# A change to a kernel

A Trainium2 kernel in Tile. Each change is traced through the code before it is run; then its result is given, and at the end why.

## The inputs

From the reference program:

~~~python
D_MODEL = 1024
BATCH = 1
SEQ = 1024
DEPTH = 1
D_MIX = D_MODEL
D_GM = D_MIX // 4
D_RG = D_MIX // 2
D_FT = D_MIX - D_GM - D_RG
GM_HEADS = 4
GM_HEAD_DIM = D_GM // GM_HEADS
GM_CHUNK = 128
RG_HEADS = 8
RG_HEAD_DIM = D_RG // RG_HEADS
RG_CONV = 4
RG_CONV_LEFT = 2
RG_C = 8.0
FT_GROUPS = 4
FT_GROUP_DIM = D_FT // FT_GROUPS
D_FF = 4 * D_MODEL
D_IN = 2 * D_GM + 2 * D_RG + D_FT
SPLITS = (D_GM, 2 * D_GM, 2 * D_GM + D_RG, 2 * D_GM + 2 * D_RG)
EPS = 1e-6
kernel_name = "hybrid_gmlp_rglru_fnet_encoder"
_drawn_inputs = setup_inputs
def setup_inputs(seed: int = 0) -> dict:
    key = jax.random.key(seed)
    ks = jax.random.split(key, 26)
    f32 = jnp.float32
    def nrm(k, shape, scale):
        return jax.random.normal(k, shape, f32) * scale
    def gain(k, shape):
        return 1.0 + 0.05 * jax.random.normal(k, shape, f32)
    u = jax.random.uniform(ks[17], (DEPTH, 2, RG_HEADS, RG_HEAD_DIM), f32, minval=0.9, maxval=0.999)
    a_base = u ** (1.0 / RG_C)
    rg_lam = jnp.log(a_base) - jnp.log1p(-a_base)
    return {
        "x": nrm(ks[0], (BATCH, SEQ, D_MODEL), 1.0),
        "c": nrm(ks[1], (BATCH, D_MODEL), 1.0),
        "w_ada": nrm(ks[2], (DEPTH, D_MODEL, 6 * D_MODEL), 0.5 * D_MODEL ** -0.5),
        "b_ada": nrm(ks[3], (DEPTH, 6 * D_MODEL), 0.01),
        "g_pre_mix": gain(ks[4], (DEPTH, D_MODEL)),
        "g_post_mix": gain(ks[5], (DEPTH, D_MODEL)),
        "w_in": nrm(ks[6], (DEPTH, D_MODEL, D_IN), D_MODEL ** -0.5),
        "gm_ln_g": gain(ks[7], (DEPTH, D_GM)),
        "gm_ln_b": nrm(ks[8], (DEPTH, D_GM), 0.01),
        "gm_w_s": nrm(ks[9], (DEPTH, GM_HEADS, GM_CHUNK, GM_CHUNK), GM_CHUNK ** -0.5),
        "gm_b_s": gain(ks[10], (DEPTH, GM_HEADS, GM_CHUNK)),
        "rg_conv_w": nrm(ks[11], (DEPTH, RG_CONV, D_RG), RG_CONV ** -0.5),
        "rg_conv_b": nrm(ks[12], (DEPTH, D_RG), 0.01),
        "rg_w_a": nrm(ks[13], (DEPTH, 2, RG_HEADS, RG_HEAD_DIM, RG_HEAD_DIM), RG_HEAD_DIM ** -0.5),
        "rg_b_a": nrm(ks[14], (DEPTH, 2, RG_HEADS, RG_HEAD_DIM), 0.01),
        "rg_w_x": nrm(ks[15], (DEPTH, 2, RG_HEADS, RG_HEAD_DIM, RG_HEAD_DIM), RG_HEAD_DIM ** -0.5),
        "rg_b_x": nrm(ks[16], (DEPTH, 2, RG_HEADS, RG_HEAD_DIM), 0.01),
        "rg_lam": rg_lam,
        "ft_w": nrm(ks[18], (DEPTH, FT_GROUPS, FT_GROUP_DIM, FT_GROUP_DIM), FT_GROUP_DIM ** -0.5),
        "ft_b": nrm(ks[19], (DEPTH, FT_GROUPS, FT_GROUP_DIM), 0.01),
        "g_mix_out": gain(ks[20], (DEPTH, D_MIX)),
        "w_out": nrm(ks[21], (DEPTH, D_MIX, D_MODEL), D_MIX ** -0.5),
        "g_pre_ff": gain(ks[22], (DEPTH, D_MODEL)),
        "g_post_ff": gain(ks[23], (DEPTH, D_MODEL)),
        "w_ff1": nrm(ks[24], (DEPTH, D_MODEL, D_FF), D_MODEL ** -0.5),
        "w_ff2": nrm(ks[25], (DEPTH, D_FF, D_MODEL), D_FF ** -0.5),
    }
def setup_inputs(seed=0):
    import zlib
    import numpy as np
    out = dict(_drawn_inputs(seed))
    spreads = {}
    factors = {'b_ada': 3.545,
     'g_pre_mix': 3.517,
     'g_post_mix': 3.531,
     'gm_ln_g': 33.548,
     'gm_ln_b': 64.0,
     'gm_b_s': 33.654,
     'rg_conv_b': 8.0,
     'rg_b_a': 64.0,
     'rg_b_x': 63.607,
     'ft_b': 39.466,
     'g_mix_out': 3.935,
     'g_pre_ff': 3.621,
     'g_post_ff': 3.984}
    for name, (base, spread) in spreads.items():
        noise = np.random.default_rng([zlib.crc32(name.encode()), seed]).standard_normal(out[name].shape)
        drawn = base * np.exp(spread * noise) if base else spread * noise
        out[name] = __import__('jax').numpy.asarray(drawn.astype(out[name].dtype))
    for name, factor in factors.items():
        out[name] = (out[name] * factor).astype(out[name].dtype)
    return out
~~~

## The kernel

This version passes the check below. Parts that the changes do not touch are left out, as marked.

~~~python
from contextlib import nullcontext
import concourse.bass as bass
import concourse.tile as tile
from concourse import mybir
from concourse._compat import with_exitstack
F32 = mybir.dt.float32
F32R = mybir.dt.float32r
AF = mybir.ActivationFunctionType
ALU = mybir.AluOpType
PSUM = bass.MemoryType.PSUM
MUL, ADD, SUB = ALU.mult, ALU.add, ALU.subtract
WARM = (1, 1, 2)
XL = 1
WP = ()
WF = True
CG = 8
FILL = False
D = 1024
S = 1024
DFF = 4096
NK = 8
EPS = 1e-6
HALF = ((0, 512), (512, 1024))
PV = {}
_n = 0
for _name, _w in (("b_ada", 48), ("g_pre_mix", 8), ("g_post_mix", 8), ("g_pre_ff", 8), ("g_post_ff", 8),
                  ("g_mix_out", 8), ("conv_w", 16), ("conv_b", 4), ("b_a", 8), ("b_x", 8), ("lam", 8),
                  ("ft_b", 2), ("ln_g", 2), ("ln_b", 2)):
    PV[_name] = (_n, _w)
    _n += _w
NPV = _n
@with_exitstack
def trunk(ctx, tc, xT, c, pv, ident, w_ada, w_k, w_in, w_v, gates, k1, k2, k3, gmft, w_out, w_ff1, w_ff2, out):
    nc = tc.nc
    const = ctx.enter_context(tc.tile_pool(name="const", bufs=1))
    pool = ctx.enter_context(tc.tile_pool(name="pool", bufs=21))
    psum = ctx.enter_context(tc.tile_pool(name="psum", bufs=8, space=PSUM))
    dram = ctx.enter_context(tc.tile_pool(name="dram", bufs=1, space=bass.MemoryType.DRAM))
    V, A, G, T = nc.vector, nc.scalar, nc.gpsimd, nc.tensor
    def tt(name, dt=F32, n=1024):
        return pool.tile([128, n], dt, tag="t", name=name)
    def th(name, dt=F32, n=512):
        return pool.tile([128, n], dt, tag="h", name=name, bufs=8)
    def pb(name="pb"):
        return psum.tile([128, 512], F32, tag="b", name=name)
    def pa(name="pa"):
        return [pb(name), pb(name)]
    def act2(out, ps, func, **kw):
        for h, (a, b) in enumerate(HALF):
            A.activation(out=out[:, a:b], in_=ps[h], func=func, **kw)
    def ctile(name, n, dt=F32, bufs=1):
        return const.tile([128, n], dt, name=name, tag=name, bufs=bufs)
    pvt = ctile("pvt", NPV)
    idt = ctile("idt", 128)
    ones = ctile("ones", 128)
    eps = ctile("eps", 1)
    mod = ctile("mod", 48)
    ab = ctile("ab", 56)
    sp = ctile("sp", 64)
    HL = const.tile([128, 8, 2, 1024], F32R, name="HL", tag="HL")
    big = const.tile([128, 8, 1024], F32, name="big", tag="big")
    x1d = dram.tile([8, 128, 1024], F32, name="x1d", tag="x1d")
    a1, b1, a2, b2, g1, g2, bp1 = (ab[:, i * 8:i * 8 + 8] for i in range(7))
    def col(name, i, n=1):
        a = PV[name][0] + i
        return pvt[:, a:a + n]
    clock = [0.0]
    tasks = []
    busy = [False]
    class Task:
        def __init__(self, gen, delay):
            self.gen, self.at, self.done = gen, clock[0] + delay, False
            tasks.append(self)
        def step(self):
            busy[0] = True
            try:
                self.at = clock[0] + (next(self.gen) or 0.0)
            except StopIteration:
                self.done = True
                tasks.remove(self)
            busy[0] = False
    def spawn(gen, delay=0.0):
        return Task(gen, delay)
    def pump():
        if busy[0]:
            return
        n = 0
        while n < 64:
            due = [t for t in tasks if t.at <= clock[0]]
            if not due:
                return
            min(due, key=lambda t: t.at).step()
            n += 1
    def join(*ts):
        for t in ts:
            while not t.done:
                t.step()
    pe = [None]
    def behind():
        return tc.issue_after(pe[0]) if pe[0] is not None else nullcontext()
    def mm(o, w, x, start, stop, more=False):
        pe[0] = T.matmul(o, w, x, start=start, stop=stop, skip_group_check=more).ins
        n = 1
        for d in o.shape[1:]:
            n *= d
        clock[0] += n / 2400.0 * (4 if w.dtype == F32 else 1)
    def mm3(outs, wh, wl, xs, start, stop, more=False):
        n = len(outs)
        for i in range(n):
            mm(outs[i], wh, xs[i][0], start, False, more)
        for i in range(n):
            mm(outs[i], wh, xs[i][1], False, False, more)
        for i in range(n):
            mm(outs[i], wl, xs[i][0], False, stop, more)
        pump()
    ld = [None]
    def load(src, n=1024, name="raw", tag="r"):
        r = pool.tile([128, n], F32, tag=tag, name=name, bufs={"r": 4}.get(tag))
        ld[0] = nc.sync.dma_start(out=r, in_=src).ins
        return r
    def split(src, n=1024, hi=None, lo=None, eng=None):
        hi = tt("hi", F32R, n) if hi is None else hi
        lo = tt("lo", F32R, n) if lo is None else lo
        A.copy(hi, src)
        (eng or V).tensor_tensor(out=lo, in0=src, in1=hi, op=SUB)
        return hi, lo
    wlist = []
    for m in (0, 1, 4, 5):
        wlist.append((("in", m), w_in[m], G))
    for i in range(2):
        wlist.append((("v", i), w_v[i], G))
    for m in (6, 7):
        wlist.append((("in", m), w_in[m], G))
    KO = (6, 7, 0, 1, 2, 3, 4, 5)
    for k in KO:
        wlist.append((("out", k), w_out[k], G))
    for f in range(4):
        wlist.append((("1", f), w_ff1[f], V))
    for b in (0, 1):
        for f in (2 * b, 2 * b + 1):
            wlist.append((("2", f), w_ff2[f], V))
    for f in (30, 31):
        wlist.append((("2", f), w_ff2[f], V))
    windex = {key: i for i, (key, _, _) in enumerate(wlist)}
    wtile, wpos = {}, [0]
    def prep_to(i):
        while wpos[0] <= min(i, len(wlist) - 1):
            key, src, eng = wlist[wpos[0]]
            wtile[key] = split(load(src, tag="r"), eng=eng)
            wpos[0] += 1
    def want(key, ahead=2):
        prep_to(windex[key] + ahead)
        return wtile[key]
    def hx(k, a, b):
        return HL[:, k, 0, a:b], HL[:, k, 1, a:b]
    def rstd(ss, n, dst, w=512, rs=None, warm=(0, 0)):
        c = w // 128
        rs = dst if rs is None else rs
        with behind():
            for i in range(warm[0]):
                mm(dst, zero[:, 0:128], cond[:, 0:512], i == 0, False)
            for i in range(c):
                mm(rs[:, i:i + 1], ss[:, i * 128:(i + 1) * 128], ones[:, 0:1], True, True)
            for i in range(warm[0], warm[0] + warm[1]):
                mm(dst, zero[:, 0:128], cond[:, 0:512], i == 0, False)
        sd = ctile("sd", 8, bufs=4)
        dg = th("dg")
        A.activation(out=sd[:, 0:c], in_=rs[:, 0:c], func=AF.Sqrt, scale=1.0 / n, bias=eps)
        with vafter():
            V.reciprocal(sd[:, 4:4 + c], sd[:, 0:c])
        dgi = V.tensor_tensor(out=dg[:, 0:w].rearrange("p (i j) -> p i j", i=c),
                              in0=idt.unsqueeze(1).to_broadcast([128, c, 128]),
                              in1=sd[:, 4:4 + c].unsqueeze(2).to_broadcast([128, c, 128]), op=MUL)
        vlast[0] = dgi.ins if vlast[0] is not None else None
        yield 2.6
        with behind():
            mm(dst[:, 0:w], ones, dg[:, 0:w], sum(warm) == 0, True)
    vlast = [None]
    def vnext(inst):
        vlast[0] = inst.ins
        return inst
    def vafter():
        return tc.issue_after(vlast[0]) if vlast[0] is not None else nullcontext()
    def run(gen):
        for _ in gen:
            pass
    crow = pool.tile([1, 1024], F32, tag="t", name="crow")
    nc.sync.dma_start(out=crow, in_=c)
    nc.sync.dma_start(out=pvt, in_=pv)
    G.memset(ones, 1.0)
    zero = th("zero")
    G.memset(zero, 0.0)
    def load_x(hh, m):
        a, b = HALF[hh]
        nc.sync.dma_start(out=big[:, m:m + 2, a:b], in_=xT[m:m + 2, :, a:b].rearrange("m p s -> p m s"))
    for m in range(0, 8, 2):
        load_x(0, m)
        if m == 0:
            nc.sync.dma_start(out=idt, in_=ident)
    cond = tt("cond")
    cps = pa("cb")
    for h, (a, b) in enumerate(HALF):
        mm(cps[h], ones[0:1, :], crow[:, a:b], True, True)
        th0 = A.activation(out=cond[:, a:b], in_=cps[h], func=AF.Tanh, scale=0.5)
        V.scalar_tensor_tensor(out=cond[:, a:b], in0=cond[:, a:b], scalar=1.0, in1=cps[h], op0=ADD, op1=MUL)
    ssl, ssa = [None], [None]
    def xsum(hh, m, ss, eng):
        a, b = HALF[hh]
        for k in (m, m + 1):
            if k == 0:
                A.activation(out=ss, in_=big[:, k, a:b], func=AF.Square)
                continue
            sq = th("sq")
            ssa[0] = A.activation(out=sq, in_=big[:, k, a:b], func=AF.Square).ins
            ssl[0] = eng.tensor_tensor(out=ss, in0=ss, in1=sq, op=ADD).ins
    wr, ar, wka, wkb = {}, {}, {}, {}
    def stage_load(k):
        if k > 0 and WF:
            wr[k] = load(w_k[k], 768, "wkr", "r")
        ar[k] = (load(w_ada[8 + k], tag="t"), load(w_ada[k], tag="t"))
        if k == 0 or not WF:
            wr[k] = load(w_k[k], 768, "wkr", "r")
    def dot_a(k, r1):
        V.scalar_tensor_tensor(out=r1, in0=r1, scalar=0.5, in1=cond, op0=MUL, op1=MUL,
                               accum_out=mod[:, 8 + k:9 + k])
        vnext(V.scalar_tensor_tensor(out=a1[:, k:k + 1], in0=mod[:, 8 + k:9 + k], scalar=bp1[:, k:k + 1],
                                     in1=col("g_pre_mix", k), op0=ADD, op1=MUL))
    def dot_b(k, r0):
        if k > 0:
            G.tensor_tensor(out=r0, in0=r0, in1=cond, op=MUL)
            A.activation(out=r0, in_=r0, func=AF.Copy, scale=0.5, accum_out=mod[:, k:k + 1])
        else:
            V.scalar_tensor_tensor(out=r0, in0=r0, scalar=0.5, in1=cond, op0=MUL, op1=MUL, accum_out=mod[:, 0:1])
        vnext(V.tensor_scalar(out=b1[:, k:k + 1], in0=mod[:, k:k + 1], scalar1=col("b_ada", k), scalar2=None, op0=ADD))
    def stage_w(k):
        WKE = G if k in WP else V
        raw = wr.pop(k)
        if k % 2 == 0:
            wka[k // 2] = tt("wka", F32R)
        wa, wb = wka[k // 2], tt("wkb", F32R)
        o = (k % 2) * 512
        split(raw[:, 0:256], 256, wa[:, o:o + 256], wa[:, o + 256:o + 512])
        split(raw[:, 256:768], 512, wb[:, 0:512], wb[:, 512:1024], WKE)
        wkb[k] = wb
    def stage_mod(k):
        r1, r0 = ar.pop(k)
        dot_a(k, r1)
        stage_w(k)
        dot_b(k, r0)
        vlast[0] = None
    hv = []
    def stage_h(k, hh, rx):
        a, b = HALF[hh]
        xk = big[:, k, a:b]
        hv.append(V.scalar_tensor_tensor(out=xk, in0=xk, scalar=a1[:, k:k + 1], in1=rx[hh], op0=MUL, op1=MUL).ins)
        A.activation(out=HL[:, k, 0, a:b], in_=xk, func=AF.Identity, bias=b1[:, k:k + 1])
        V.scalar_tensor_tensor(out=HL[:, k, 1, a:b], in0=xk, scalar=b1[:, k:k + 1], in1=HL[:, k, 0, a:b],
                               op0=ADD, op1=SUB)
    def kw(k, m):
        if m < 2:
            o = (k % 2) * 512 + m * 128
            return wka[k // 2][:, o:o + 128], wka[k // 2][:, o + 256:o + 384]
        o = (m - 2) * 128
        return wkb[k][:, o:o + 128], wkb[k][:, o + 512:o + 640]
    def stage_mm(k, hh, ps, ms):
        for m in ms:
            mm3([ps[m]], *kw(k, m), [hx(k, *HALF[hh])], k == 0 and not (m == 0 and hh == 0 and WARM[2] > 0), k == 7)
    stage_load(0)
    stage_load(1)
    rx = pa("rx")
    ss0 = th("ss")
    for m in range(0, 8, 2):
        xsum(0, m, ss0, V)
    with tc.issue_after(ssa[0]):
        A.activation(out=eps, in_=zero[:, 0:1], func=AF.Sqrt)
    G.tensor_scalar(out=eps, in0=eps, scalar1=0.0, scalar2=EPS, op0=MUL, op1=ADD)
    V.tensor_scalar(out=bp1, in0=col("b_ada", 8, 8), scalar1=1.0, scalar2=None, op0=ADD)
    r1, r0 = ar.pop(0)
    with tc.issue_after(ssl[0]):
        dot_a(0, r1)
    run(rstd(ss0, D, rx[0], rs=pb("rs"), warm=WARM[0:2]))
    ps = [pb("zk%d" % i) for i in range(6)]
    for i in range(WARM[2]):
        mm(ps[0], zero[:, 0:128], cond[:, 0:512], i == 0, False)
    with vafter():
        dot_b(0, r0)
    with vafter():
        stage_h(0, 0, rx)
    vlast[0] = None
    stage_w(0)
    stage_load(2)
    stage_mod(1)
    vlast[0] = None
    ss1 = th("ss")
    def evac_z(m, ps, hh, eng):
        a, b = HALF[hh]
        src = ps[m]
        if eng is A:
            A.copy(big[:, 2 + m, a:b], src)
        else:
            V.tensor_copy(big[:, 2 + m, a:b], src)
    for k in range(8):
        stage_mm(k, 0, ps, range(6))
        if k + 1 < 8:
            stage_h(k + 1, 0, rx)
        if k + 3 < 8:
            stage_load(k + 3)
        if XL <= k < XL + 4:
            load_x(1, 2 * (k - XL))
        if k + 2 < 8:
            stage_mod(k + 2)
        if XL < k <= XL + 4:
            xsum(1, 2 * (k - XL) - 2, ss1, V)
        if k == max(6, XL + 4):
            run(rstd(ss1, D, rx[1]))
    def consts():
        lam = col("lam", 0, 8)
        V.tensor_scalar(out=s0, in0=lam, scalar1=-1.0, scalar2=None, op0=MUL)
        V.tensor_tensor(out=s1, in0=lam, in1=s0, op=ALU.max)
        A.activation(out=s2, in_=s1, func=AF.Exp, scale=-1.0)
        with tc.issue_after(hv[CG]):
            V.tensor_scalar(out=s1, in0=s2, scalar1=2.0, scalar2=None, op0=ADD)
        V.reciprocal(s1, s1)
        V.tensor_tensor(out=s1, in0=s1, in1=s2, op=MUL)
        V.tensor_tensor(out=s2, in0=s1, in1=s1, op=MUL)
        V.tensor_scalar(out=s3, in0=s2, scalar1=2.0 / 19, scalar2=2.0 / 17, op0=MUL, op1=ADD)
        for q in (15, 13, 11, 9, 7, 5, 3, 1):
            V.tensor_tensor(out=s3, in0=s3, in1=s2, op=MUL)
            V.tensor_scalar(out=s3, in0=s3, scalar1=2.0 / q, scalar2=None, op0=ADD)
        V.tensor_tensor(out=s3, in0=s3, in1=s1, op=MUL)
        V.tensor_scalar(out=s0, in0=s0, scalar1=0.0, scalar2=None, op0=ALU.max)
        V.tensor_tensor(out=s3, in0=s3, in1=s0, op=ADD)
        V.tensor_scalar(out=m4, in0=s3, scalar1=-4.0, scalar2=None, op0=MUL)
        V.tensor_scalar(out=p2, in0=s3, scalar1=2.0, scalar2=None, op0=MUL)
        V.tensor_scalar(out=bah, in0=col("b_a", 0, 8), scalar1=0.5, scalar2=None, op0=MUL)
        V.tensor_scalar(out=bxh, in0=col("b_x", 0, 8), scalar1=0.5, scalar2=None, op0=MUL)
    s0, s1, s2, s3 = (sp[:, i * 8:i * 8 + 8] for i in range(4))
    m4, p2, bah, bxh = (sp[:, i * 8:i * 8 + 8] for i in range(4, 8))
    evac_z(0, ps, 0, A)
    stage_h(0, 1, rx)
    evac_z(1, ps, 0, V)
    evac_z(2, ps, 0, A)
    evac_z(3, ps, 0, V)
    stage_h(1, 1, rx)
    evac_z(4, ps, 0, A)
    evac_z(5, ps, 0, V)
    consts()
    ps = [pb("zk0"), pb("zk1")]
    for k in range(8):
        stage_mm(k, 1, ps, (0, 1))
        if k + 2 < 8:
            stage_h(k + 2, 1, rx)
    evac_z(0, ps, 1, A)
    evac_z(1, ps, 1, V)
    def ada(blk):
        r = load(w_ada[blk], tag="r")
        V.scalar_tensor_tensor(out=r, in0=r, scalar=0.5, in1=cond, op0=MUL, op1=MUL,
                               accum_out=mod[:, blk:blk + 1])
    def vec(dst, blk, gname, one):
        V.tensor_tensor(out=dst, in0=mod[:, blk:blk + 8], in1=col("b_ada", blk, 8), op=ADD)
        if one:
            V.tensor_scalar(out=dst, in0=dst, scalar1=1.0, scalar2=None, op0=ADD)
        if gname:
            V.tensor_tensor(out=dst, in0=dst, in1=col(gname, 0, 8), op=MUL)
    def ada_all():
        for blk in range(16, 48):
            ada(blk)
            yield 2.6
        vec(g1, 16, "g_post_mix", False)
        vec(b2, 24, None, False)
        vec(a2, 32, "g_pre_ff", True)
        vec(g2, 40, "g_post_ff", False)
    def z_mm(m, halves=(0, 1), p=None, ahead=2):
        wh, wl = want(("in", m), ahead)
        p = pa("z") if p is None else p
        for k in range(8):
            cs = slice(k * 128, k * 128 + 128)
            mm3([p[h] for h in halves], wh[:, cs], wl[:, cs],
                [hx(k, *HALF[h]) for h in halves], k == 0, k == 7)
        return p
    xr_t, xs_t = {}, {}
    def conv(t):
        z = big[:, 2 + t, :]
        xr = tt("xr")
        V.tensor_scalar(out=xr, in0=z, scalar1=col("conv_w", 8 + t), scalar2=col("conv_b", t), op0=MUL, op1=ADD)
        for k, (o0, o1, i0, i1) in ((0, (2, 1024, 0, 1022)), (1, (1, 1024, 0, 1023)), (3, (0, 1023, 1, 1024))):
            V.scalar_tensor_tensor(out=xr[:, o0:o1], in0=z[:, i0:i1], scalar=col("conv_w", k * 4 + t),
                                   in1=xr[:, o0:o1], op0=MUL, op1=ADD)
            yield 0.9
        xr_t[t] = xr
        xs_t[t] = split(xr)
    gs_t = {}
    def gate_w(t):
        gr = load(gates[t], 512, "graw")
        gs = tt("gs", F32R)
        split(gr, 512, gs[:, 0:512], gs[:, 512:1024])
        gs_t[t] = gs
    def rg(t):
        gs = gs_t.pop(t)
        xh, xl = xs_t.pop(t)
        xr = xr_t.pop(t)
        st = []
        for d in range(2):
            i = d * 4 + t
            ti, av = big[:, 2 + t, :] if d == 0 else tt("ti"), tt("av")
            pp = []
            for j in range(2):
                o = (d * 2 + j) * 128
                p = pa("gz")
                mm3(p, gs[:, o:o + 128], gs[:, 512 + o:640 + o],
                    [(xh[:, a:b], xl[:, a:b]) for a, b in HALF], True, True)
                pp.append(p)
                yield 0.1
            for h, (a, b) in enumerate(HALF):
                A.activation(out=pp[0][h], in_=pp[0][h], func=AF.Tanh, scale=0.5, bias=bah[:, i:i + 1])
            for h, (a, b) in enumerate(HALF):
                A.activation(out=ti[:, a:b], in_=pp[1][h], func=AF.Tanh, scale=0.5, bias=bxh[:, i:i + 1])
            for h, (a, b) in enumerate(HALF):
                A.activation(out=av[:, a:b], in_=pp[0][h], func=AF.Exp, scale=m4[:, i:i + 1], bias=m4[:, i:i + 1])
            for h, (a, b) in enumerate(HALF):
                last = A.activation(out=pp[0][h], in_=pp[0][h], func=AF.Tanh, scale=p2[:, i:i + 1],
                                    bias=p2[:, i:i + 1])
            V.scalar_tensor_tensor(out=ti, in0=ti, scalar=1.0, in1=xr, op0=ADD, op1=MUL)
            V.scalar_tensor_tensor(out=ti, in0=av, scalar=1.0, in1=ti, op0=ADD, op1=MUL)
            st.append((pp[0], ti, av))
            yield 2.5
        with tc.issue_after(last.ins):
            for d in range(2):
                for h in range(2):
                    A.activation(out=st[d][0][h], in_=st[d][0][h], func=AF.Sqrt, scale=0.25)
        yield 1.0
        for d in range(2):
            sq, ti, av = st[d]
            for h, (a, b) in enumerate(HALF):
                V.tensor_tensor(out=ti[:, a:b], in0=ti[:, a:b], in1=sq[h], op=MUL)
            if d == 0:
                V.tensor_tensor_scan(ti, av, ti, 0.0, op0=MUL, op1=ADD)
            else:
                V.tensor_tensor_scan(ti[:, ::-1], av[:, ::-1], ti[:, ::-1], 0.0, op0=MUL, op1=ADD)
            yield 1.2
        G.tensor_tensor(out=st[0][1], in0=st[0][1], in1=st[1][1], op=ADD)
    def norm_group(ks, n):
        for h, (a, b) in enumerate(HALF):
            s = th("gss")
            for j, k in enumerate(ks):
                if j == 0:
                    A.activation(out=s, in_=big[:, k, a:b], func=AF.Square)
                else:
                    q = th("gsq")
                    A.activation(out=q, in_=big[:, k, a:b], func=AF.Square)
                    V.tensor_tensor(out=s, in0=s, in1=q, op=ADD)
            yield 2.0
            rp = pb("grs")
            yield from rstd(s, n, rp)
            for k in ks:
                yk = big[:, k, a:b]
                V.scalar_tensor_tensor(out=yk, in0=yk, scalar=col("g_mix_out", k), in1=rp, op0=MUL, op1=MUL)
            yield 0.8
    def ysplit(k, hh):
        a, b = HALF[hh]
        split(big[:, k, a:b], 512, HL[:, k, 0, a:b], HL[:, k, 1, a:b])
    vs = []
    def v_mm(i):
        wv = [want(("v", j)) for j in range(2)]
        vs.append(tt("vs"))
        p = pa("vp")
        for n in range(4):
            o = p[n // 2][:, (n % 2) * 256:(n % 2) * 256 + 256]
            s = (i * 4 + n) * 128
            for k in range(8):
                xh, xl = hx(k, s, s + 128)
                wh, wl = (w[:, (k % 4) * 256:(k % 4) * 256 + 256] for w in wv[k // 4])
                mm(o, xh, wh, k == 0, False)
                mm(o, xh, wl, False, False)
                mm(o, xl, wh, False, k == 7)
                pump()
        act2(vs[i], p, AF.Gelu_apprx_tanh)
    kt = {}
    def ft_fold(t):
        z = big[:, 6 + t, :]
        P = tt("pq")
        G.tensor_copy(P[:, 0:513:512], z[:, 0:513:512])
        G.tensor_tensor(out=P[:, 1:512], in0=z[:, 1:512], in1=z[:, 1023:512:-1], op=ADD)
        G.tensor_tensor(out=P[:, 513:1024], in0=z[:, 1:512], in1=z[:, 1023:512:-1], op=SUB)
        q = P[:, 512:1024]
        F = tt("fo")
        G.tensor_tensor(out=F[:, 0:256], in0=P[:, 0:256], in1=P[:, 512:256:-1], op=ADD)
        G.tensor_tensor(out=F[:, 256:512], in0=P[:, 0:256], in1=P[:, 512:256:-1], op=SUB)
        G.memset(F[:, 512:513], 0.0)
        G.tensor_tensor(out=F[:, 513:768], in0=q[:, 1:256], in1=q[:, 511:256:-1], op=SUB)
        G.tensor_tensor(out=F[:, 768:1023], in0=q[:, 1:256], in1=q[:, 511:256:-1], op=ADD)
        G.tensor_copy(F[:, 1023:1024], q[:, 256:257])
        ex = th("ex", F32, 128)
        G.memset(ex, 0.0)
        G.tensor_copy(ex[:, 0:1], P[:, 256:257])
        return F, ex
    def ft_g():
        gt = th("ftg")
        p = pb("gp")
        for t in range(2):
            for i in range(2):
                o = (t * 2 + i) * 128
                mm(p[:, o:o + 128], kt[2][:, 514 + i * 128:642 + i * 128], gm[:, 768 + t * 128:896 + t * 128],
                   True, True)
        A.copy(gt, p)
        return gt
    def ft_a(t, F, ex, gt):
        p = pa("fa")
        for j in range(8):
            o = (t * 2 + j // 4) * 128
            mm(p[j // 4][:, (j % 4) * 128:(j % 4) * 128 + 128], F[:, j * 128:j * 128 + 128], gt[:, o:o + 128], True, True)
            pump()
        q = pb("fx")
        mm(q[:, 0:128], ex, gt[:, t * 256:t * 256 + 128], True, True)
        at, ax = tt("at"), th("ax", F32, 128)
        act2(at, p, AF.Copy)
        A.copy(ax, q[:, 0:128])
        return at, ax
    def ft_b(t, at, ax):
# ... lines 520 to 534 left out
        b = col("ft_b", t)
        sn = [th("sn", F32, 257), th("sn", F32, 256)]
        A.copy(sn[0], Es)
        A.copy(sn[1], Os)
        Es, Os = sn
        V.scalar_tensor_tensor(out=y[:, 0:513:2], in0=Ec, scalar=b, in1=Es, op0=ADD, op1=SUB)
        V.scalar_tensor_tensor(out=y[:, 514:1024:2], in0=Ec[:, 255:0:-1], scalar=b, in1=Es[:, 255:0:-1], op0=ADD, op1=ADD)
        V.scalar_tensor_tensor(out=y[:, 1:512:2], in0=Oc, scalar=b, in1=Os, op0=ADD, op1=SUB)
        V.scalar_tensor_tensor(out=y[:, 513:1024:2], in0=Oc[:, ::-1], scalar=b, in1=Os[:, ::-1], op0=ADD, op1=ADD)
    def rg_all():
        for t in range(4):
            if t + 1 < 4:
                gate_w(t + 1)
                nxt = conv(t + 1)
            else:
                nxt = iter(())
            for w in rg(t):
                yield w
                next(nxt, None)
            for w in nxt:
                yield w
    gate_w(0)
    run(conv(0))
    trg = spawn(rg_all(), 6.5)
    for m in range(2, 6):
        p = {m: pb("zk")}
        for k in range(8):
            stage_mm(k, 1, p, (m,))
        evac_z(m, p, 1, V if m % 2 else A)
        if m == 2:
            prep_to(0)
            kt[2] = load(k2, 770, "k2", "t")
            gm = load(gmft, 1024, "gm", "t")
        if m == 3:
            prep_to(1)
            for i, src, n in ((1, k1, 771), (3, k3, 1024)):
                kt[i] = load(src, n, "k%d" % i, "t")
    gt = ft_g()
    F = [ft_fold(t) for t in range(2)]
    for t in range(1):
        act2(big[:, t, :], z_mm(t, ahead=1), AF.Copy)
    FA = [ft_a(t, *F[t], gt) for t in range(2)]
# ... lines 577 to 588 left out
        A.activation(out=big[:, t, :], in_=big[:, t, :], func=AF.Gelu_apprx_tanh)
    for t in range(2):
        A.activation(out=graw[t], in_=graw[t], func=AF.Gelu_apprx_tanh)
        V.tensor_tensor(out=big[:, 2 + t, :], in0=big[:, 2 + t, :], in1=graw[t], op=MUL)
# ... lines 593 to 599 left out
    def vchunk(n):
        return vs[n // 4][:, (n % 4) * 256:(n % 4) * 256 + 256]
# ... lines 602 to 606 left out
        A.activation(out=rsv[:, 0:8], in_=mv3[:, :, 1], func=AF.Sqrt, bias=eps)
        yield 0.1
        V.reciprocal(rsv[:, 0:8], rsv[:, 0:8])
        V.scalar_tensor_tensor(out=rsv[:, 8:16], in0=mv3[:, :, 0], scalar=-1.0, in1=rsv[:, 0:8], op0=MUL, op1=MUL)
# ... lines 611 to 617 left out
    def smix():
        tg = th("tg", F32, 256)
        p = pb("rw")
        for h in range(4):
# ... lines 622 to 645 left out
    def gate(t, p, halves):
        a, b = HALF[halves[0]][0], HALF[halves[-1]][1]
        g = th("gg", F32, b - a)
        for h in halves:
            A.activation(out=g[:, HALF[h][0] - a:HALF[h][1] - a], in_=p[h], func=AF.Gelu_apprx_tanh)
        y = big[:, 2 + t, a:b]
        V.tensor_tensor(out=y, in0=y, in1=g, op=MUL)
# ... lines 653 to 659 left out
        V.tensor_tensor(out=big[:, t, :], in0=big[:, t, :], in1=sgt[t], op=MUL)
    tgf.append(spawn(norm_group((0, 1), 256), 2.0))
    def norm_rg(hh):
        a, b = HALF[hh]
        s = th("gss")
        for j, k in enumerate((2, 3, 4, 5)):
            if j == 0:
                A.activation(out=s, in_=big[:, k, a:b], func=AF.Square)
            else:
                q = th("gsq")
                A.activation(out=q, in_=big[:, k, a:b], func=AF.Square)
                V.tensor_tensor(out=s, in0=s, in1=q, op=ADD)
        yield 2.6
        rp = pb("grs")
        yield from rstd(s, 512, rp)
        for k in (2, 3, 4, 5):
            yk = big[:, k, a:b]
# ... lines 677 to 689 left out
    def o_evac(m, hh, p):
        a, b = HALF[hh]
        A.copy(big[:, m, a:b], p)
        if m == 0:
            osum[hh] = th("os")
            A.activation(out=osum[hh], in_=p, func=AF.Square)
        else:
            q = th("oq")
            A.activation(out=q, in_=p, func=AF.Square)
            V.tensor_tensor(out=osum[hh], in0=osum[hh], in1=q, op=ADD)
    def proj(hh, outer, late):
        a, b = HALF[hh]
        n = 4 if outer else 0
        ps = [pb("op%d" % i) for i in range(n)]
        for j, k in enumerate(KO if outer else ()):
            if j == 4:
                join(*late)
# ... lines 707 to 719 left out
    def load_half(src, m, hh):
        a, b = HALF[hh]
        xh = pool.tile([128, 512], F32, tag="y", name="xh", bufs=4)
        nc.sync.dma_start(out=xh, in_=src[m][:, a:b])
        return xh
    def resid(hh):
        a, b = HALF[hh]
        r1 = pb("r1")
        yield from rstd(osum[hh], D, r1)
        s = th("xs")
        for m in range(8):
            o = big[:, m, a:b]
# ... lines 732 to 734 left out
            if m == 0:
                A.activation(out=s, in_=o, func=AF.Square)
            else:
                q = th("xq")
                A.activation(out=q, in_=o, func=AF.Square)
                V.tensor_tensor(out=s, in0=s, in1=q, op=ADD)
            yield 2.1
        yield 2.0
        r2 = pb("r2")
        yield from rstd(s, D, r2)
        for m in range(8):
            o = big[:, m, a:b]
            u = th("u2")
            V.scalar_tensor_tensor(out=u, in0=o, scalar=a2[:, m:m + 1], in1=r2, op0=MUL, op1=MUL)
            A.activation(out=HL[:, m, 0, a:b], in_=u, func=AF.Identity, bias=b2[:, m:m + 1])
# ... lines 750 to 758 left out
    def ff1(f, halves, ahead=2):
# ... lines 760 to 762 left out
        if len(halves) == 2:
# ... lines 764 to 766 left out
            ft[f] = (hi, lo)
        else:
            hl = tt("fhl", F32R)
            hi, lo = ft[f, halves[0]] = hl[:, 0:512], hl[:, 512:1024]
# ... lines 771 to 775 left out
        for h in halves:
            A.activation(out=r[:, HALF[h][0] - a:HALF[h][1] - a], in_=p[h], func=AF.Relu)
        A.activation(out=hi, in_=r, func=AF.Square)
        V.tensor_tensor(out=r, in0=r, in1=r, op=MUL)
        V.tensor_tensor(out=lo, in0=r, in1=hi, op=SUB)
    def ff2(b, halves, first, ahead=2):
        fs = (2 * b, 2 * b + 1)
        ws = [want(("2", f), ahead) for f in fs]
        for m in range(8):
# ... lines 785 to 789 left out
            for h in halves:
                acc = big[:, m, HALF[h][0]:HALF[h][1]]
                if first:
                    V.tensor_copy(acc, p[h])
                else:
                    V.tensor_tensor(out=acc, in0=acc, in1=p[h], op=ADD)
    order = [None]
    def hlsplit(raw, eng, name):
        t = tt(name, F32R)
        with tc.issue_after(order[0]) if order[0] is not None else nullcontext():
            order[0] = A.copy(t[:, 0:512], raw).ins
        eng.tensor_tensor(out=t[:, 512:1024], in0=raw, in1=t[:, 0:512], op=SUB)
        return t[:, 0:512], t[:, 512:1024]
    def comb(x, y, op, eng, name):
        t = th(name)
        eng.tensor_tensor(out=t, in0=x, in1=y, op=op)
        return t
    hT = {}
    def h_comb(p):
        def raw(k, h):
            t = th("hr")
            a, b = HALF[h]
            G.tensor_tensor(out=t, in0=HL[:, k, 0, a:b], in1=HL[:, k, 1, a:b], op=ADD)
            return t
# ... lines 814 to 825 left out
        V.tensor_tensor(out=dst[1], in0=T4, in1=dst[0], op=SUB)
# ... lines 827 to 832 left out
    class FF1:
        def __init__(self, b):
            self.b, self.S, self.W = b, {}, {}
        def load(self):
            b = self.b
            wa, wb = (load(w_ff1[f]) for f in (2 * b, 2 * b + 1))
            self.a = wa[:, 0:512], wa[:, 512:1024], wb[:, 0:512], wb[:, 512:1024]
        def prep(self, i):
            a11, a12, a21, a22 = self.a
            S, q = self.S, O1[i]
            if q == "M6":
                S[1] = comb(a21, a22, ADD, G, "S1")
                S[2] = comb(S[1], a11, SUB, G, "S2")
            raw = {"M1": lambda: a11, "M2": lambda: a12, "M4": lambda: a22, "M5": lambda: S[1],
                   "M6": lambda: S[2], "M7": lambda: comb(a11, a21, SUB, G, "S3"),
                   "M3": lambda: comb(a12, S[2], SUB, V, "S4")}[q]()
            self.W[q] = hlsplit(raw, G, "wc")
        def step(self, i):
            q = O1[i]
            if i == 0:
                self.y = [pool.tile([128, 512], F32, tag="y", name="y", bufs=4) for _ in range(4)]
# ... lines 854 to 861 left out
            for k in range(4):
                cs = slice(k * 128, k * 128 + 128)
                mm3([p], wh[:, cs], wl[:, cs], [hT[q, k]], first and k == 0, k == 3, not first)
            if q == "M1":
                A.copy(c21, p)
            elif q == "M2":
                A.activation(out=c11, in_=p, func=AF.Relu)
                A.activation(out=c11, in_=c11, func=AF.Square)
            elif q == "M6":
                V.tensor_tensor(out=c21, in0=c21, in1=p, op=ADD)
# ... lines 872 to 876 left out
            elif q == "M4":
                V.tensor_tensor(out=c21, in0=c21, in1=p, op=SUB)
                self.act(c21)
            else:
                V.tensor_tensor(out=c12, in0=c12, in1=p, op=ADD)
                self.act(c12)
                self.act(c22)
                ya_t[self.b] = self.y
        def act(self, c):
            A.activation(out=c, in_=c, func=AF.Relu)
            A.activation(out=c, in_=c, func=AF.Square)
    class FF2:
        def __init__(self, b):
            self.b, self.S, self.W, self.X = b, {}, {}, {}
        def load(self):
            b = self.b
            ra, rb = (load(w_ff2[f]) for f in (2 * b, 2 * b + 1))
            self.a = ra[:, 0:512], rb[:, 0:512], ra[:, 512:1024], rb[:, 512:1024]
        def prep(self, i):
            a11, a12, a21, a22 = self.a
            S, q = self.S, O2[i]
            if q == "M5":
                S[1] = comb(a21, a22, ADD, G, "S1")
            if q == "M3":
                S[2] = comb(S[1], a11, SUB, G, "S2")
            raw = {"M1": lambda: a11, "M2": lambda: a12, "M4": lambda: a22, "M5": lambda: S[1],
                   "M6": lambda: S[2], "M7": lambda: comb(a11, a21, SUB, G, "S3"),
                   "M3": lambda: comb(S[2], a12, SUB, V, "S4")}[q]()
            self.W[q] = hlsplit(raw, G, "wc")
        def xprep(self, i):
            b11, b12, b21, b22 = ya_t[self.b]
            S, q = self.S, O2[i]
            if q == "M4":
                S["T1"] = comb(b12, b11, SUB, V, "T1")
                S["T2"] = comb(b22, S["T1"], SUB, V, "T2")
            raw = {"M1": lambda: b11, "M2": lambda: b21, "M3": lambda: b22, "M5": lambda: S["T1"],
                   "M6": lambda: S["T2"], "M4": lambda: comb(S["T2"], b21, SUB, V, "T4"),
                   "M7": lambda: comb(b22, b12, SUB, V, "T3")}[q]()
            self.X[q] = hlsplit(raw, V, "xc")
        def step(self, i):
            q = O2[i]
            first = q not in ("M1", "M5", "M3")
            if first:
                self.p = [pb("f2") for _ in range(4)]
# ... lines 921 to 923 left out
            for m in range(4):
                cs = slice(m * 128, m * 128 + 128)
                mm3([ps[m]], wh[:, cs], wl[:, cs], [x], first, True, not first)
            for m in range(4):
                acc, op = {"M2": (big[:, 4 + m, 0:512], SUB), "M1": (big[:, m, 0:512], ADD),
# ... lines 929 to 933 left out
    def last(b, lo, hi, final):
# ... lines 935 to 939 left out
        for j in range(8 // g):
# ... lines 941 to 947 left out
            V.tensor_tensor(out=acc, in0=acc, in1=p[:, 0:g * n].rearrange("p (m s) -> p m s", m=g), op=ADD)
            q = th("fq", F32, g * n)
            A.activation(out=q.rearrange("p (m s) -> p m s", m=g), in_=acc, func=AF.Square)
            if final or j < 2:
                sums.append(q)
            else:
                V.tensor_tensor(out=sums[j % 2], in0=sums[j % 2], in1=q, op=ADD)
            for m in range(j * g, j * g + g):
                A.activation(out=big[:, m, lo:hi], in_=big[:, m, lo:hi], func=AF.Copy, scale=g2[:, m:m + 1])
        return sums
    def finish(sums, lo, hi, wait, engs, hold=()):
# ... lines 959 to 969 left out
        if n == 128:
            parts = [t[:, e * n:e * n + n] for t in sums for e in range(g)]
            with behind():
                for j, t in enumerate(parts):
                    mm(r[:, 0:n], ones, t, j == 0, j == len(parts) - 1)
            rr = th("rr", F32, n)
            A.activation(out=rr, in_=r[:, 0:n], func=AF.Sqrt, scale=1.0 / D, bias=eps)
            V.reciprocal(rr, rr)
        else:
            with behind():
                for i in range(c):
# ... lines 981 to 983 left out
            sd = ctile("sd", 8, bufs=4)
            dg = th("dgt", F32, n)
            A.activation(out=sd[:, 0:c], in_=r[:, 0:c], func=AF.Sqrt, scale=1.0 / D, bias=eps)
            V.reciprocal(sd[:, 4:4 + c], sd[:, 0:c])
# ... lines 988 to 995 left out
        for j in range(8 // g):
# ... lines 997 to 999 left out
            engs[j].tensor_tensor(out=o, in0=o, in1=xin[m // mt][:, m % mt:m % mt + g, :], op=ADD)
            if g > 1 or j % 2 == 1:
                m = m if g > 1 else m - 1
                e = m + max(g, 2)
                nc.sync.dma_start(out=out[m:e, :, lo:hi].rearrange("m p s -> p m s"), in_=big[:, m:e, lo:hi])
            yield 0.9
# ... lines 1006 to 1011 left out
    def h_all():
        for p in range(4):
            h_comb(p)
            yield 4.0
    B0 = 2
    b1s = {b: FF1(b) for b in range(B0, 16)}
    b2s = {b: FF2(b) for b in range(B0, 15)}
    b1s[B0].load()
    for f in range(4):
        ff1(f, (1,))
# ... lines 1022 to 1026 left out
        V.tensor_tensor(out=big[:, m, 512:1024], in0=big[:, 4 + m, 512:1024], in1=big[:, m, 512:1024], op=SUB)
        V.tensor_tensor(out=big[:, 4 + m, 512:1024], in0=big[:, 4 + m, 512:1024], in1=big[:, 4 + m, 0:512], op=SUB)
        V.tensor_tensor(out=big[:, 4 + m, 0:512], in0=big[:, 4 + m, 0:512], in1=big[:, m, 0:512], op=SUB)
    OFF, LEAD, XLEAD, LOAD = 3.0, 4.0, 3.0, 8.0
    ev = []
    for b in range(B0, 16):
        t0 = 14.0 * (b - B0)
        if b > B0:
            ev.append((t0 - LOAD, b1s[b].load, ()))
        for i in range(7):
            ev.append((t0 + 2 * i - LEAD, b1s[b].prep, (i,)))
            ev.append((t0 + 2 * i, b1s[b].step, (i,)))
        if b < 15:
            t0 += 14.0 + OFF
            ev.append((t0 - LOAD, b2s[b].load, ()))
            for i in range(7):
                ev.append((t0 + 2 * i - LEAD, b2s[b].prep, (i,)))
# ... lines 1044 to 1053 left out
        V.tensor_tensor(out=big[:, 4 + m, 0:512], in0=big[:, 4 + m, 0:512], in1=big[:, m, 0:512], op=ADD)
# ... lines 1055 to 1064 left out
    for t in tf:
        while not t.done and t.at < 1e8:
            t.step()
    join(*tf)
def _layout(inp):
# ... lines 1070 to 1112 left out
    return {
# ... lines 1114 to 1116 left out
        "ident": np.eye(128, dtype=f32),
        "w_ada": f("w_ada")[0].T.reshape(48, 128, 1024),
        "w_k": w_in[:, 1024:].reshape(8, 128, 768),
        "w_in": wi,
        "w_v": wv,
# ... lines 1122 to 1128 left out
def kernel(**inputs):
# ... lines 1130 to 1134 left out
    for name, a in _layout(inputs).items():
        a = np.ascontiguousarray(a)
        arrays[f"in_{name}_dram"] = a
        args.append(nc.dram_tensor(f"in_{name}_dram", a.shape, mybir.dt.from_np(a.dtype), kind="ExternalInput").ap())
    args.append(nc.dram_tensor("out_0_dram", (8, 128, 1024), F32, kind="ExternalOutput").ap())
# ... lines 1140 to 1145 left out
~~~

## The check

Each version is built for the chip and then run in the instruction-level simulator with its race detector on. The run must end, and the outputs must be finite and agree with the reference within bounds. A version can fail by a data race, a semaphore race, a deadlock, NaN or inf, wrong values, a read of memory that it has not written, or a refusal by the build. The simulator fills memory that was never written with NaN and refuses most reads of bytes that still belong to an earlier tile. Tile gives a tile its slot at its first write; tiles of one tag take their slots in the order in which the code first writes them, while other ready work may be reordered; a deadlock over slots is found when the kernel is built.

## Change 1, to the kernel above

~~~diff
--- before.py
+++ after.py
@@ -10,7 +10,10 @@
 PSUM = bass.MemoryType.PSUM
 MUL, ADD, SUB = ALU.mult, ALU.add, ALU.subtract
 WARM = (1, 1, 2)
-XL = 1
+XL = 5
+AF1 = 2
+DB = ()
+MO = 0
 WP = ()
 WF = True
 CG = 8
@@ -199,7 +202,12 @@
             nc.sync.dma_start(out=idt, in_=ident)
     cond = tt("cond")
     cps = pa("cb")
+    sq0 = {}
     for h, (a, b) in enumerate(HALF):
+        if h == 1:
+            for k in (0, 1):
+                sq0[k] = th("sq")
+                A.activation(out=sq0[k], in_=big[:, k, 0:512], func=AF.Square)
         mm(cps[h], ones[0:1, :], crow[:, a:b], True, True)
         th0 = A.activation(out=cond[:, a:b], in_=cps[h], func=AF.Tanh, scale=0.5)
         V.scalar_tensor_tensor(out=cond[:, a:b], in0=cond[:, a:b], scalar=1.0, in1=cps[h], op0=ADD, op1=MUL)
@@ -215,18 +223,18 @@
             ssl[0] = eng.tensor_tensor(out=ss, in0=ss, in1=sq, op=ADD).ins
     wr, ar, wka, wkb = {}, {}, {}, {}
     def stage_load(k):
-        if k > 0 and WF:
-            wr[k] = load(w_k[k], 768, "wkr", "r")
-        ar[k] = (load(w_ada[8 + k], tag="t"), load(w_ada[k], tag="t"))
-        if k == 0 or not WF:
-            wr[k] = load(w_k[k], 768, "wkr", "r")
+        if k < AF1:
+            ar[k] = (load(w_ada[8 + k], tag="t"), load(w_ada[k], tag="t"))
+        else:
+            ar[k] = (load(w_ada[k], tag="t"), load(w_ada[8 + k], tag="t"))[::-1]
+        wr[k] = load(w_k[k], 768, "wkr", "r")
     def dot_a(k, r1):
         V.scalar_tensor_tensor(out=r1, in0=r1, scalar=0.5, in1=cond, op0=MUL, op1=MUL,
                                accum_out=mod[:, 8 + k:9 + k])
         vnext(V.scalar_tensor_tensor(out=a1[:, k:k + 1], in0=mod[:, 8 + k:9 + k], scalar=bp1[:, k:k + 1],
                                      in1=col("g_pre_mix", k), op0=ADD, op1=MUL))
     def dot_b(k, r0):
-        if k > 0:
+        if k not in DB:
             G.tensor_tensor(out=r0, in0=r0, in1=cond, op=MUL)
             A.activation(out=r0, in_=r0, func=AF.Copy, scale=0.5, accum_out=mod[:, k:k + 1])
         else:
@@ -269,8 +277,20 @@
     stage_load(1)
     rx = pa("rx")
     ss0 = th("ss")
-    for m in range(0, 8, 2):
-        xsum(0, m, ss0, V)
+    sqs = th("sqs")
+    for k in range(2, 8):
+        sq0[k] = th("sq")
+        if k == 7:
+            V.tensor_tensor(out=sq0[7], in0=big[:, 7, 0:512], in1=big[:, 7, 0:512], op=MUL)
+        else:
+            ssa[0] = A.activation(out=sq0[k], in_=big[:, k, 0:512], func=AF.Square).ins
+    V.tensor_tensor(out=ss0, in0=sq0[0], in1=sq0[1], op=ADD)
+    V.tensor_tensor(out=sqs, in0=sq0[2], in1=sq0[3], op=ADD)
+    V.tensor_tensor(out=ss0, in0=ss0, in1=sq0[4], op=ADD)
+    V.tensor_tensor(out=sqs, in0=sqs, in1=sq0[5], op=ADD)
+    V.tensor_tensor(out=ss0, in0=ss0, in1=sq0[6], op=ADD)
+    V.tensor_tensor(out=sqs, in0=sqs, in1=sq0[7], op=ADD)
+    ssl[0] = V.tensor_tensor(out=ss0, in0=ss0, in1=sqs, op=ADD).ins
     with tc.issue_after(ssa[0]):
         A.activation(out=eps, in_=zero[:, 0:1], func=AF.Sqrt)
     G.tensor_scalar(out=eps, in0=eps, scalar1=0.0, scalar2=EPS, op0=MUL, op1=ADD)
@@ -311,8 +331,16 @@
             stage_mod(k + 2)
         if XL < k <= XL + 4:
             xsum(1, 2 * (k - XL) - 2, ss1, V)
-        if k == max(6, XL + 4):
+        if k == XL + 4:
             run(rstd(ss1, D, rx[1]))
+    z0 = []
+    if XL > 3:
+        for k in range(8, XL + 5):
+            if XL <= k < XL + 4:
+                load_x(1, 2 * (k - XL))
+            if XL < k <= XL + 4:
+                xsum(1, 2 * (k - XL) - 2, ss1, V)
+        run(rstd(ss1, D, rx[1]))
     def consts():
         lam = col("lam", 0, 8)
         V.tensor_scalar(out=s0, in0=lam, scalar1=-1.0, scalar2=None, op0=MUL)
~~~

### Trace

1. The hunks in order.
- Constants: `XL` goes from 1 to 5; `AF1 = 2`, `DB = ()`, `MO = 0` are added. `MO` is not used in the printed lines.
- `cond` loop: at `h == 1`, two tiles `sq0[0]`, `sq0[1]` (pool tag "h", `bufs=8`, [128, 512] fp32) are written by ScalarE from `big[:, 0:2, 0:512]`.
- `stage_load`: load order of the two tag "t" tiles swaps for k ≥ 2; the tag "r" load comes last.
- `dot_b`: k = 0 now takes the GpSimd and ScalarE path into `mod[:, 0:1]`.
- First sum of squares: `xsum(0, ...)` is replaced by `sqs`, `sq0[2..7]` (all tag "h") and seven VectorE adds into `ss0` and `sqs`.
- Main loop: the `rstd(ss1, D, rx[1])` condition becomes `k == XL + 4`.
- A tail loop over k = 8, 9 issues `load_x(1, ...)`, `xsum(1, ...)`, then `rstd` into PSUM `rx[1]` (tag "b"). `z0` is unused.

2. Is `big[:, 0:2, 0:512]` written before the early squares? `load_x(0, 0)` stands above the `cond` loop and fills `big[:, 0:2, 0:512]`. The write precedes the read in program order, so Tile has the dependency. Operands are SBUF fp32 on ScalarE, legal.

3. Tag "h" has 8 slots: `pool.tile([128, n], dt, tag="h", name=name, bufs=8)`. A slot is taken at the first write, in code order. First writes in the new code:
- slot 1: `zero`, by `G.memset(zero, 0.0)`
- slots 2, 3: `sq0[0]`, `sq0[1]`, in the `cond` loop
- `ss0 = th("ss")` and `sqs = th("sqs")` are declared but not yet written, so they take nothing
- slots 4 to 8: `sq0[2]`, `sq0[3]`, `sq0[4]`, `sq0[5]`, `sq0[6]`, by `A.activation(out=sq0[k], ..., func=AF.Square)`
- ninth: `sq0[7]`, by `V.tensor_tensor(out=sq0[7], in0=big[:, 7, 0:512], ...)`
- tenth: `ss0`; eleventh: `sqs`.

The functions called between these writes include `stage_load(0)` and `stage_load(1)`, which use tags "t" and "r" only; no other tag "h" tile is written between them, so the count stands. `sq0[7]` finds 8 of 8 slots held.

4. Can any of the eight holders be released before `sq0[7]` is written? A tile is released after its last accessor.
- `sq0[0]` and `sq0[1]` are read only by `V.tensor_tensor(out=ss0, in0=sq0[0], in1=sq0[1], op=ADD)`. That instruction is the first write of `ss0`. It needs a ninth slot of its own and comes after the first write of `sq0[7]` in tag order.
- `sq0[2]` and `sq0[3]` are read only by `V.tensor_tensor(out=sqs, in0=sq0[2], in1=sq0[3], op=ADD)`, the first write of `sqs`, with the same need.
- `sq0[4]` and `sq0[6]` are read by adds with `in0=ss0`; `sq0[5]` by an add with `in0=sqs`. These follow the first writes of `ss0` and `sqs` as data dependencies.
- `zero` remains.

5. Can `zero` be freed early? Its readers are the `eps` activation `in_=zero[:, 0:1]`, the warm matmuls in `rstd(ss0, ..., warm=WARM[0:2])`, and the two warm matmuls into `ps[0]`. With `WARM[0:2] = (1, 1)`, `rstd` issues one matmul on `zero`, then four matmuls `mm(rs[:, i:i + 1], ss[:, i * 128:(i + 1) * 128], ...)` reading `ss0`, then a second on `zero`.

The `behind()` block adds an edge only to `pe[0]` as it stood on entry, so suppose that the scheduler moves the second warm matmul ahead of the four. The two matmuls `mm(ps[0], zero[:, 0:128], cond[:, 0:512], ...)` are still left. The first of them is the first write of `ps[0]`, tag "b". First writes of tag "b" in code order are `cps[0]`, `cps[1]`, `rx[0]`, `rs`, then `ps[0]`. The first write of `rs` is the matmul that reads `ss0[:, 0:128]`. So `ps[0]` follows `rs`, `rs` follows the finished `ss0`, and `zero` is held until after `ss0` exists.

6. Does the count depend on `zero`? Take its slot as free. `sq0[7]` then takes it, and `sq0[0..7]` fill all 8 slots. `ss0` needs a ninth while both of its inputs must stay live, and every other `sq0` reader waits on `ss0` or on `sqs`, which is in the same position. The cycle is: first write of `ss0` waits for a slot; a slot waits for a release of some `sq0[k]`; each release waits for the first write of `ss0` or `sqs`. No reordering breaks it, since both first adds write new tiles and neither writes in place.

7. Why the earlier code had no such cycle: in `xsum`, k = 0 writes `ss` directly, and each `sq` is read at once by `eng.tensor_tensor(out=ss, in0=ss, in1=sq, op=ADD)` into a tile that already has its slot. The need was `zero`, `ss0` and one `sq`, 3 of 8.

8. `stage_load` and `dot_b`. For k = 2 the tuple is (`w_ada[2]`, `w_ada[10]`), reversed to (`w_ada[10]`, `w_ada[2]`), so `r1, r0 = ar.pop(k)` keeps its meaning. For k = 0, `G.tensor_tensor(out=r0, in0=r0, in1=cond)` has SBUF operands only, and ScalarE writes `mod[:, 0:1]` before `V.tensor_scalar(out=b1[:, 0:1], ...)` reads it. `0.5 * sum(r0 * cond)` is the same value. Both hunks are sound.

9. Second half of x with `XL = 5`. `load_x(1, 2 * (k - 5))` runs at k = 5, 6, 7 with m = 0, 2, 4, and at k = 8 in the tail with m = 6. `xsum(1, 2 * (k - 5) - 2, ...)` runs at k = 6, 7 with m = 0, 2, and at k = 8, 9 with m = 4, 6. Each sum follows its load by one trip, and k = 0 of `xsum` first writes `ss1`. `k == 9` never holds in `range(8)`, so `rstd(ss1, D, rx[1])` runs once, after the tail and before `stage_h(0, 1, rx)`. The loads fill `big[:, :, 512:1024]`, while `stage_h(k, 0)` and `evac_z(m, ps, 0)` touch columns 0:512; the ranges are disjoint.

10. PSUM tag "b" at the later `rstd`: `rx[0]`, `ps[0..5]` and `rx[1]` make at most 8 of 8, with `cps` and `rs` read out and released earlier. The accumulations into `ps[0..5]` have their `stop` at k = 7, before `rx[1]` is written. That fits. The partly omitted functions run later and do not bear on this.

11. Weighing. The reordered loads, the `dot_b` path and the delayed second half all trace clean. The tag "h" cycle of steps 3 to 6 holds on every schedule: `zero` and seven squares fill the 8 slots, and no reader of a square can run without a further slot. A deadlock over slots is found when the kernel is built, so it should be met before any simulation. The forecast is a deadlock reported by the build, at the first write of `sq0[7]` or `ss0`.

Verdict before the run: it deadlocks (chance of passing: 2 in 100).

### Result

The version deadlocked.

~~~text
DeadlockException: Deadlock detected!
Tile sq_126 (needed by I-127, InstTensorTensor from kernel.py::284) is waiting for a slot of tag 'h' of pool 'pool' (bufs=8); all of that tag's slots are held by sq_116, sq_118, sq_120, sq_122, sq_124, sq_93, sq_95, zero_80.
Tile graw_956 (needed by I-957, InstDMACopy from kernel.py::122) is waiting for a slot of tag 'r' of pool 'pool' (bufs=4); all of that tag's slots are held by graw_657, graw_793, raw_637, raw_742.
Tile xh_2464 (needed by I-2465, InstDMACopy from kernel.py::751) is waiting for a slot of tag 'y' of pool 'pool' (bufs=4); all of that tag's slots are held by xh_2383, xh_2395, xh_2419, xh_2439.
If the tiles on a line above must be live at the same time, raise bufs= for their tag or give some of them another tag.
  line 1168, in kernel: with tile.TileContext(nc) as tc:
~~~

## Trying a fix

Steps 3 to 6 found it. In the message `sq_126` is `sq0[7]`; `sq_93` and `sq_95` are `sq0[0]`, `sq0[1]`; `sq_116` to `sq_124` are `sq0[2]` to `sq0[6]`; `zero_80` is the eighth holder. The tag 'r' and 'y' lines likely follow.

~~~diff
--- before.py
+++ after.py
@@ -279,4 +279,5 @@
     ss0 = th("ss")
     sqs = th("sqs")
+    V.tensor_tensor(out=ss0, in0=sq0[0], in1=sq0[1], op=ADD)
     for k in range(2, 8):
         sq0[k] = th("sq")
@@ -285,10 +286,9 @@
         else:
             ssa[0] = A.activation(out=sq0[k], in_=big[:, k, 0:512], func=AF.Square).ins
-    V.tensor_tensor(out=ss0, in0=sq0[0], in1=sq0[1], op=ADD)
-    V.tensor_tensor(out=sqs, in0=sq0[2], in1=sq0[3], op=ADD)
-    V.tensor_tensor(out=ss0, in0=ss0, in1=sq0[4], op=ADD)
-    V.tensor_tensor(out=sqs, in0=sqs, in1=sq0[5], op=ADD)
-    V.tensor_tensor(out=ss0, in0=ss0, in1=sq0[6], op=ADD)
-    V.tensor_tensor(out=sqs, in0=sqs, in1=sq0[7], op=ADD)
+        if k == 3:
+            V.tensor_tensor(out=sqs, in0=sq0[2], in1=sq0[3], op=ADD)
+        elif k > 3:
+            acc = sqs if k % 2 else ss0
+            V.tensor_tensor(out=acc, in0=acc, in1=sq0[k], op=ADD)
     ssl[0] = V.tensor_tensor(out=ss0, in0=ss0, in1=sqs, op=ADD).ins
     with tc.issue_after(ssa[0]):
~~~

Each add now follows its squares. First writes run `zero`, `sq0[0]`, `sq0[1]`, `ss0`, `sq0[2]`, `sq0[3]`, `sqs`, `sq0[4]`, eight in all; `sq0[5]` takes a slot released by the first add, and later squares likewise. The two chains and their order of additions are unchanged. Tag "b" still peaks at 8 with `rx[1]`. The remaining risk is a second fault in the `XL = 5` tail or an omitted part, which the build had not reached. Chance of passing: 88 in 100.

The patched version passed the check.

The run confirms that the slot deadlock is gone and that the delayed second half of x and the new `dot_b` path build and agree in the simulator; the patched version was not run on a chip. The patch cures the fault and keeps both chains. It gives up some freedom: `sq0[5]` must wait for the first add, and `sq0[7]` is written in code after the adds up to `sq0[6]`.

## Why change 1 failed

The rule comes from Tile's allocation: as the check states it, a tile takes its slot at its first write, in code order within a tag; and it keeps the slot until its last use has run. A reader that must first write a new tile of the same full tag cannot free anything.

The kernel before the change was protected because `xsum` added each `sq` at once into `ss`, a tile that already had its slot.

No valid assignment of 8 slots exists for the order of the failing version.

On a chip. The build stops while the instructions are being ordered, so no program exists and nothing reaches a chip.

The trace in hindsight. Step 3 decided it by its count, and steps 4 to 6 closed the ways out; these steps hold. The result settles the doubt of step 11, "at the first write of `sq0[7]` or `ss0`": it is `sq0[7]`, since `zero` is still listed as a holder, as step 5 argued. Steps 8 to 10 concern lines that the patched version keeps unchanged, and that version passed in the simulator, though no run tested those hunks alone. The slot count rests on no left-out line.

To carry over. When a change turns a running sum into a batch of temporaries that are all written before any is read, count the live tiles of the tag in first-write order against `bufs`, long-lived ones such as `zero` included. Check also whether the instruction that would release them needs a fresh slot of the same tag.
